# A change to a kernel

A Trainium2 kernel in raw Bass. Each change is traced through the code before it is run; then its result is given, and at the end why.

## The inputs

From the reference program:

~~~python
D_MODEL = 1024
BATCH = 1
SEQ = 256
DEPTH = 2
N_BRANCH = 5
BRANCH_W = D_MODEL // 4
HG_HEADS = 4
HG_DK = BRANCH_W // HG_HEADS
HG_CHUNK = 64
CONF_K = 31
SC_K = 3
AT_HEADS = 4
AT_KV_HEADS = 2
AT_HD = BRANCH_W // AT_HEADS
AT_BLOCK = 128
AT_WINDOW = 128
REL_BUCKETS = 32
REL_MAX_DIST = 128
MEM_LEN = 256
MEM_HEADS = 4
MEM_HD = BRANCH_W // MEM_HEADS
EPS = 1e-6
IN_COLS = (
    BRANCH_W, BRANCH_W, BRANCH_W, BRANCH_W, BRANCH_W,
    BRANCH_W, BRANCH_W, BRANCH_W,
    BRANCH_W, BRANCH_W, BRANCH_W, BRANCH_W,
    BRANCH_W, AT_KV_HEADS * AT_HD, AT_KV_HEADS * AT_HD, BRANCH_W,
    BRANCH_W, BRANCH_W,
)
IN_WIDTH = sum(IN_COLS)
F32 = jnp.float32
HEAD_DIM = 64
ROPE_THETA = 10000.0
Q_BLOCK = 128
LN_EPS = 1e-5
NSA_HEADS = 8
NSA_KV_HEADS = 2
NSA_GROUP = NSA_HEADS // NSA_KV_HEADS
CMP_BLOCK = 32
CMP_STRIDE = 16
CMP_HIDDEN = 2 * HEAD_DIM
SLC_BLOCK = 64
SLC_TOPN = 16
WINDOW = 512
FORCE_BONUS = 1.0e4
MOBA_HEADS = 8
MOBA_BLOCK = 256
MOBA_TOPK = 3
SB_HEADS = 16
def setup_inputs(seed=0):
    out = dict(first_inputs(seed))
    for name, value in second_inputs(seed + 1).items():
        if name != "x":
            out[name + "_2"] = value
    return out
def setup_inputs(seed=0):
    import zlib
    import numpy as np
    out = dict(_drawn_inputs(seed))
    spreads = {}
    factors = {'conf_ln_b': 4.198,
     'attn_sink': 50.099,
     'mem_norm': 4.721,
     'nsa_cmp_pos_k_2': 64.0,
     'nsa_cmp_pos_v_2': 42.163,
     'moe_b_grp_2': 21.747,
     'moe_b_rt_2': 25.899,
     'hg_lb_logits': 2.794,
     'conf_dw_b': 4.245,
     'conf_ln_g': 3.189,
     'hg_onorm': 2.695,
     'rel_bias': 3.022}
    for name, (base, spread) in spreads.items():
        noise = np.random.default_rng([zlib.crc32(name.encode()), seed]).standard_normal(out[name].shape)
        drawn = base * np.exp(spread * noise) if base else spread * noise
        out[name] = jnp.asarray(drawn.astype(out[name].dtype))
    for name, factor in factors.items():
        out[name] = (out[name] * factor).astype(out[name].dtype)
    return out
~~~

## The kernel

This version passes the check below. Parts that the changes do not touch are left out, as marked.

~~~python
import math
from contextlib import ExitStack
import numpy as np
import concourse.bass as bass
from concourse import mybir
F32 = mybir.dt.float32
F32R = mybir.dt.float32r
I32 = mybir.dt.int32
U32 = mybir.dt.uint32
ALU = mybir.AluOpType
ACT = mybir.ActivationFunctionType
AX_X = mybir.AxisListType.X
# ... lines 13 to 16 left out
RING = 3
# ... lines 18 to 39 left out
def build(nc, io, out_dram, stop=None):
    x_d, mem_d = io["x"], io["mem"]
    DEPTH, D = io["norm_pre"].shape
    S = x_d.shape[1]
    M = mem_d.shape[1]
    W = io["conf_ln_g"].shape[1]
    CONF_K, SC_K = io["conf_dw_w"].shape[1], io["sc_w"].shape[1]
    NBR = io["w_gate"].shape[1]
    AT_HEADS = io["attn_sink"].shape[1]
    REL_BUCKETS = io["rel_bias"].shape[0]
    T, KT, CT = S // P, D // P, W // P
    HD = 64
# ... lines 52 to 57 left out
    with ctx:
        sb = lambda name, shape, dt=F32: ctx.enter_context(nc.sbuf_tensor(name, shape, dt))
        sem = lambda name: ctx.enter_context(nc.semaphore(name))
# ... lines 61 to 76 left out
        early = sb("early", [P, 9 * P + T * S])
        ident, mean64 = early[:, 0:P], early[:, P:2 * P]
        dmask = early[:, 2 * P:9 * P].rearrange("p (i n) -> p i n", i=7)
        causal = early[:, 9 * P:9 * P + T * S].rearrange("p (t n) -> p t n", t=T)
        ones = sb("ones", [P, P])
        meanW = sb("meanW", [P, P])
# ... lines 83 to 103 left out
        rwH, rwL = (sb(name, [P, KT, io["moe_b_grp_2"].shape[1] + io["moe_w_gate_2"].shape[1]], F32R)
                    for name in ("rwH", "rwL"))
        n_exp = io["moe_w_gate_2"].shape[1]
# ... lines 107 to 114 left out
        ones_row = ones[:, 0:1].to_broadcast([P, S])
        banks = [ctx.enter_context(nc.psum_tensor(f"bank{i}", [P, 512], F32)) for i in range(8)]
        N_EXP, HID = io["moe_w_gate_2"].shape[1], io["moe_w_gate_2"].shape[3]
        N_GRP = io["moe_b_grp_2"].shape[1]
        GE = N_EXP // N_GRP
        NL = N_GRP + N_EXP
        CMP_BLOCK = io["nsa_cmp_pos_k_2"].shape[1]
# ... lines 122 to 169 left out
        filled = [sem(f"bank{i}_filled") for i in range(8)]
# ... lines 171 to 174 left out
        consts_made, rstd_ready, normed, memL_ready, tanh_ready, fe_ready, lnf_ready = map(
            sem, ("consts_made", "rstd_ready", "normed", "memL_ready", "tanh_ready", "fe_ready", "lnf_ready"))
# ... lines 177 to 196 left out
        items = {}
        turn = [0]
        def open_bank(pe, key, hold=False):
            b = turn[0]
            while b in held:
                b = (b + 1) % 8
            turn[0] = (b + 1) % 8
            if uses[b]:
                pe.wait_ge(emptied[b], uses[b])
            uses[b] += 1
            items[key] = (b, uses[b])
            if hold:
                held.add(b)
            return banks[b]
        def fills(key):
            held.discard(items[key][0])
            splits_by[key] = len(splits)
            return filled[items[key][0]], 1
        def filled_at(key):
            return filled[items[key][0]], items[key][1]
        def empties(key):
            return emptied[items[key][0]], 1
# ... lines 219 to 237 left out
            n = len(splits)
            splits.append(len(chunks))
            chunks.append((parts, last_item, n, width))
            pe.wait_ge(split_ready, n + 1)
            return wH[:, n % 2, :], wL[:, n % 2, :]
        def rows8(w, c0, n, at=0):
            return (at, n, w[:, c0:c0 + n].rearrange("(k p) n -> p k n", p=P))
        PROWS, n_plain = {}, 0
        for l in range(DEPTH):
            for name, n in (("npre", KT // CT), ("nmem", KT // CT), ("dw", CONF_K), ("dwb", 1), ("lng", 1), ("lnb", 1),
                            ("scw", SC_K), ("lb", 2), ("onorm", 1)):
                PROWS[name, l] = n_plain
                n_plain += n
        n_rows = n_plain + CMP_BLOCK // 2
        assert n_rows <= P and io["param_rows"].shape[0] == n_rows
        def pcol(name, j, r=0):
            return PC[:, j, PROWS[name] + r:PROWS[name] + r + 1]
        rel_d = nc.dram_tensor("rel_spread", (AT_HEADS, P, 512), F32, kind="Internal")
        block = ctx.enter_context(nc.Block())
        AKV = 13
        BR_HG, BR_CF, BR_SC, BR_AT, BR_MEM = range(5)
        ORDER = (BR_SC, BR_HG, BR_MEM, BR_AT, BR_CF)
        PRE = ("cb", "ca", "cz")
        FILL = (("sc", "sv"), ("sb",), ("sz", "mq"), ("mk",), ("mv", "mz"), ("aq",), ("ak",), ("az",),
                ("hz",))
        COL = dict(hq=0, hf=1, hb=2, hi=3, hz=4, ca=5, cb=6, cz=7, sb=8, sc=9, sv=10, sz=11, aq=12, az=14, mq=15,
                   mz=16)
        GATE_SEQ = [(n, j) for n in ORDER for j in range(NCH)]
        LEVELS = [128, 64, 32, 16, 8, 4, 2, 1, 0]
        ASTEPS = 2 * HEADS + 2
        TAPS = [(j, k) for j in range(CT) for k in range(CONF_K)]
        MEAN_AT, VAR_AT, CONF_AT = 7, 10, 12
        TAP_PLAN = [1] * (len(LEVELS) - 1) + [2] * ASTEPS
        TAP_PLAN += [-(-(len(TAPS) - sum(TAP_PLAN)) // MEAN_AT)] * MEAN_AT
        head_slot = lambda h: h // 2 + 2 * (h % 2)
        SOFT = [(kind, 2 * a + b) for a in range(NSA_H // 2) for kind in ("slc", "win") for b in range(2)]
        SOFT += [("moba", h) for h in range(MOBA_H)]
        comb = rt[:, 0:2 * N_EXP].rearrange("p (t e) -> p t e", t=T)
        def out_key(i):
            kind, h = SOFT[i]
            return ("fo", h // 2 + (NSA_H // 2 if kind == "moba" else 0))
        last_soft = {out_key(i): i for i in range(len(SOFT))}
        n_late = 4
        SHARED = (0, 3, 4)
        down_done, pads_made = map(sem, ("down_done", "pads_made"))
        n_x = 2 if stop == "block1" else 4 if stop == "moe0" else 2 + 2 * DEPTH
        @block.tensor
# ... lines 285 to 290 stand in the diff
                    if (first, second)[t] is not None:
                        eng.wait_ge((first, second)[t], nth(pe, (first, second)[t]))
                    for i in range(KT // 2):
                        for k in range(2):
                            last = nc.tensor.transpose(open_[i][:, k * S + t * P:k * S + (t + 1) * P],
                                                       src[:, t, (2 * i + k) * P:(2 * i + k + 1) * P], ident)
                        if t == T - 1:
                            last.then_inc(*fills((tag, i)))
            def transposed(tag):
                return [emptied_at((tag, i)) for i in range(KT // 2)]
            def columns(key, parts, token_major=False, width=CW, arrivals=None):
                w_h, w_l = (a.rearrange("p (k n) -> p k n", k=KT) for a in next_split(eng, parts, key, width))
                ps = open_bank(eng, key)
                for m in range(2):
                    for k in range(KT):
                        if arrivals and m == 0 and k % 2 == 0:
                            eng.wait_ge(*arrivals[k // 2])
                        if token_major:
                            terms = [(h[:, k, m * P:(m + 1) * P], w[:, k, 0:width])
                                     for h, w in ((hH, w_h), (hH, w_l), (hL, w_h))]
                        else:
                            terms = [(w[:, k, m * P:(m + 1) * P], h[:, k, :])
                                     for w, h in ((w_h, hH), (w_h, hL), (w_l, hH))]
                        for i, (a, b) in enumerate(terms):
                            last = mm(ps[:, m * CW:m * CW + (width if token_major else S)], a, b,
                                      start=k == 0 and i == 0, stop=k == KT - 1 and i == 2)
                last.then_inc(*fills(key))
            def keys_values(key_k, key_v, parts):
                w_h, w_l = (a.rearrange("p (k n) -> p k n", k=KT) for a in next_split(eng, parts, key_v))
                ps = open_bank(eng, key_k)
                for k in range(KT):
                    for i, (w, h) in enumerate(((w_h, hH), (w_h, hL), (w_l, hH))):
                        last = mm(ps[:, 0:S], w[:, k, 0:P], h[:, k, :], start=k == 0 and i == 0,
                                  stop=k == KT - 1 and i == 2)
                last.then_inc(*fills(key_k))
                ps = open_bank(eng, key_v)
                for m in range(T):
                    for k in range(KT):
                        for i, (h, w) in enumerate(((hH, w_h), (hH, w_l), (hL, w_h))):
                            last = mm(ps[:, m * CW:m * CW + P], h[:, k, m * P:(m + 1) * P], w[:, k, P:2 * P],
                                      start=k == 0 and i == 0, stop=k == KT - 1 and i == 2)
                last.then_inc(*fills(key_v))
            def memory_columns(key, parts, token_major):
                w = next_chunk(eng, parts, key).rearrange("p (k n) -> p k n", k=KT)
                ps = open_bank(eng, key)
                for m in range(2):
                    for k in range(KT):
                        a, b = (MT[:, k, m * P:(m + 1) * P], w[:, k, :]) if token_major else \
# ... lines 339 to 344 stand in the diff
            for j in range(CT):
                last = nc.tensor.transpose(ps[:, j * P:j * P + n_rows], PR[0:n_rows, j * P:(j + 1) * P],
# ... lines 347 to 353 stand in the diff
                        eng.wait_ge(memL_ready, nth(pe, memL_ready))
                        memory_columns((key, l), [rows8(w_kv, 0, W)], False)
                    elif key == "mv":
                        memory_columns((key, l), [rows8(w_kv, W, W)], True)
                    elif key == "ak":
                        keys_values(("ak", l), ("av", l), [rows8(w_in, c0, W)])
                    else:
                        columns((key, l), [rows8(w_in, COL[key] * W, W)], key == "hi", arrivals=arrivals)
                def gate(g):
                    n, j = GATE_SEQ[g]
                    columns(("gate", l, g), [rows8(io["w_gate"][l, n], j * CW, CW)])
                def level(i):
                    eng.wait_ge(level_ops, nth(pe, level_ops))
                    K_, Q_ = KL[i % 2], QL[i % 2]
                    both = [open_bank(eng, ("lev", l, i, par)) for par in range(2)]
                    for hh in range(2):
                        for q in range(2):
                            if LEVELS[i] == P:
                                s0, t0 = (P, 0) if q == 0 else (0, P)
                            else:
                                s0 = t0 = q * P
                            o = hh * S
                            for par in range(2):
                                r0 = par * HD
                                last = mm(both[par][:, (2 * hh + q) * P:(2 * hh + q + 1) * P],
                                          K_[r0:r0 + HD, o + s0:o + s0 + P], Q_[r0:r0 + HD, o + t0:o + t0 + P],
                                          start=True, stop=True)
                                if hh == 1 and q == 1:
                                    last.then_inc(*fills(("lev", l, i, par)))
                def att_qk(i):
                    kind, h = ("mem", i) if i < HEADS else ("win", i - HEADS)
                    if i == 0:
                        eng.wait_ge(*emptied_at(("mk", l)))
                        eng.wait_ge(*emptied_at(("mq", l)))
                    if i == HEADS:
                        eng.wait_ge(*emptied_at(("aq", l)))
                        eng.wait_ge(*emptied_at(("ak", l)))
                    ct = h // 2
                    q_, k_ = (mq, mk) if kind == "mem" else (aq, akd)
                    kt = ct if kind == "mem" else h // (AT_HEADS // 2)
                    both = [open_bank(eng, ("qk", l, i + a)) for a in range(2)]
                    for t in range(T):
                        for a in range(2):
                            r0 = a * HD
                            last = mm(both[a][:, t * S:(t + 1) * S],
                                      q_[r0:r0 + HD, ct * S + t * P:ct * S + (t + 1) * P],
                                      k_[r0:r0 + HD, kt * S:(kt + 1) * S], start=True, stop=True)
                            if t == T - 1:
                                last.then_inc(*fills(("qk", l, i + a)))
                def att_transpose(i):
                    eng.wait_ge(probs_ready, nth(pe, probs_ready))
                    key = ("pt", l, i)
                    ps = open_bank(eng, key)
                    for s in range(T):
                        for t in range(T):
                            last = nc.tensor.transpose(ps[:, s * S + t * P:s * S + (t + 1) * P],
                                                       L[:, i % 2, t, s * P:(s + 1) * P], ident)
                    last.then_inc(*fills(key))
                def att_pv(i):
# ... lines 413 to 415 left out
                    ps = open_bank(eng, key, hold=True) if h == 0 else banks[items[key][0]]
# ... lines 417 to 422 left out
                    for s in range(T):
                        for a in range(2):
                            v_ = MV[:, s, (h + a) * HD:(h + a + 1) * HD] if i < HEADS else \
                                AV[:, s, ct * HD:(ct + 1) * HD]
                            last = mm(ps[a * HD:(a + 1) * HD, ct * S:(ct + 1) * S], v_, PT[:, a, s, :],
# ... lines 428 to 446 left out
                ps = open_bank(eng, key)
                for ct in range(HEADS // 2):
                    for s in range(T):
                        for h in (2 * ct, 2 * ct + 1):
                            r0 = (h % 2) * HD
                            rhs = SC[:, head_slot(h), 1:4:2, :] if s == 0 else SC[:, head_slot(h), 0:3:2, :]
                            last = mm(ps[r0:r0 + HD, ct * S:(ct + 1) * S], HV[:, s, h * HD:(h + 1) * HD], rhs,
                                      start=s == 0, stop=s == T - 1)
                last.then_inc(*fills(key))
                if l == 0:
                    eng.wait_ge(rel_loaded, 32)
                    eng.wait_ge(consts_made, nth(pe, consts_made))
                    for h in range(AT_HEADS):
                        ps = open_bank(eng, ("rel", h))
                        mm(ps[:, :], relrow[0:REL_BUCKETS + 1, h:h + 1].to_broadcast([REL_BUCKETS + 1, P]), reltab,
                           start=True, stop=True).then_inc(*fills(("rel", h)))
                for i in range(ASTEPS):
# ... lines 464 to 467 left out
                    if i == 1:
                        eng.wait_ge(*emptied_at(("ho", l)))
                        key = ("hms", l)
                        ps = open_bank(eng, key)
                        mm(ps[:, :], mean64, KL[0], start=True, stop=True).then_inc(*fills(key))
# ... lines 473 to 477 left out
                for n in ORDER:
                    if n in (BR_MEM, BR_AT):
                        eng.wait_ge(*emptied_at(("pv", l, (BR_MEM, BR_AT).index(n))))
                    else:
                        eng.wait_ge(y_ready, nth(pe, y_ready))
                    b = l * NBR + g // NCH
                    eng.wait_ge(branch_loaded[b % 2], 16 * (b // 2 + 1))
                    wb = wb_slots[b % 2].rearrange("p (k n) -> p k n", k=CT)
                    for j in range(NCH):
                        key = ("br", l, g)
                        ps = open_bank(eng, key)
                        for m in range(2):
                            for k in range(CT):
                                last = mm(ps[:, m * S:(m + 1) * S], wb[:, k, (2 * j + m) * P:(2 * j + m + 1) * P],
                                          YT[:, n, k, :], start=k == 0, stop=k == CT - 1)
                        last.then_inc(*fills(key))
                        g += 1
                        if g + GSLOTS - 1 < len(GATE_SEQ):
                            gate(g + GSLOTS - 1)
                        if g == MEAN_AT:
                            eng.wait_ge(conv_ready, nth(pe, conv_ready))
                            key = ("cmean", l)
                            ps = open_bank(eng, key)
                            for j in range(CT):
                                last = mm(ps[:, 0:S], meanW[:, :], convc[:, j * S:(j + 1) * S], start=j == 0, stop=j == CT - 1)
                            last.then_inc(*fills(key))
                        if g == VAR_AT:
                            eng.wait_ge(cf_sq, nth(pe, cf_sq))
                            key = ("cvar", l)
                            ps = open_bank(eng, key)
                            for j in range(CT):
                                last = mm(ps[:, 0:S], meanW[:, :], QL[0][:, j * S:(j + 1) * S], start=j == 0,
                                          stop=j == CT - 1)
                            last.then_inc(*fills(key))
                for j in range(NCH):
                    columns(("out", l, j), [rows8(io["w_out"][l], j * CW, CW)], True,
                            arrivals=[(merged, nth(pe, merged)) for _ in range(NCH)] if j == 0 else None)
            if stop == "block1":
                return
            w_ab = io["ab_w_in_2"][0]
            HW_ = 2 * HD
            o_kc, o_vc, o_ks, o_vs, o_kw, o_vw = (NSA_H * HD + KV * HD * i for i in range(6))
            o_ga = NSA_H * HD + 6 * KV * HD
            o_qm = o_ga + 3 * NSA_H
            o_km, o_vm = o_qm + MOBA_H * HD, o_qm + 2 * MOBA_H * HD
            def turned(i):
                if i == 0:
                    eng.wait_ge(late_loaded, 16 * n_late)
                eng.wait_ge(*emptied_at(("rope", i)))
# ... lines 527 to 532 stand in the diff
            columns(("rope", 0), [rows8(w_ab, o_kc, CW)], arrivals=transposed(("xT", 0)))
            columns("ga", [rows8(w_ab, o_ga, 3 * NSA_H)], True, 3 * NSA_H)
            ropes = {1: 0, 2: CW, 3: o_ks, 4: o_kw, 5: o_qm, 6: o_qm + CW, 7: o_km, 8: o_km + CW}
            def compress(c):
                w1 = next_chunk(eng, [(0, None, io[("nsa_cmp_w1_k_2", "nsa_cmp_w1_v_2")[c]][0]
                                       .rearrange("(j p) n -> p j n", p=P))], ("cmp", c))
                w1 = w1.rearrange("p (j n) -> p j n", n=P)
                src = (KKc, VVc)[c].rearrange("p (h t) -> p h t", h=KV)
                if c == 0:
                    eng.wait_ge(roped, 1)
                else:
                    eng.wait_ge(*emptied_at(("rope", 0)))
                ps = open_bank(eng, ("cmp", c))
                nj = CMP_BLOCK // 2
                for j in range(nj):
                    mm(ps[:, 0:KV * NC_], w1[:, j, :],
                       src[:, :, 2 * j:2 * j + CMP_STRIDE * (NC_ - 1) + 1:CMP_STRIDE], start=j == 0, stop=j == nj - 1)
                for j in range(nj):
                    last = mm(ps[:, 32:33], w1[:, j, :], PC[:, c, n_plain + j:n_plain + j + 1],
                              start=j == 0, stop=j == nj - 1)
                last.then_inc(*fills(("cmp", c)))
            def second_layer(c):
                eng.wait_ge(gelu_done, nth(pe, gelu_done))
                if c == 0:
                    ps = open_bank(eng, "kcc")
                    mm(ps[:, 0:KV * NC_], w2k, gk[:, 0:KV * NC_], start=True, stop=True).then_inc(*fills("kcc"))
                else:
                    ps = open_bank(eng, "vcc")
                    for h in range(KV):
                        last = mm(ps[:, h * HD:(h + 1) * HD], GV[:, h * P:(h + 1) * P], w2v, start=True, stop=True)
                    last.then_inc(*fills("vcc"))
            for i, c0 in ropes.items():
                if i in SHARED:
                    keys_values(("rope", i), ("v", i), [rows8(w_ab, c0, CW)])
                else:
                    columns(("rope", i), [rows8(w_ab, c0, CW)])
                turned(i - 1)
                if i in (5, 6):
                    compress(i - 5)
                elif i in (7, 8):
                    second_layer(i - 7)
            for c in range(2):
                columns(("vm", c), [rows8(w_ab, o_vm + c * CW, CW)], True)
                if c == 0:
                    turned(len(ropes))
            eng.wait_ge(*emptied_at("kcc"))
            eng.wait_ge(roped, len(ropes) + 1)
            for par in range(2):
                ps = open_bank(eng, ("cl", par))
                r0 = par * HD
                for g in range(NSA_H // 2):
                    for t in range(T):
                        c = (2 * g + t) * 16
                        kv = g // 2
                        last = mm(ps[:, c:c + NC_], QA[r0:r0 + HD, g * S + t * P:g * S + (t + 1) * P],
                                  kcc[r0:r0 + HD, kv * NC_:(kv + 1) * NC_], start=True, stop=True)
                last.then_inc(*fills(("cl", par)))
            def full_qk(i):
# ... lines 591 to 595 left out
                both = [open_bank(eng, ("fq", i + b)) for b in range(2)]
                for t in range(T):
                    n = (t + 1) * P
                    for b in range(2):
                        r0 = b * HD
                        mm(both[b][:, t * S:t * S + n], q_[r0:r0 + HD, ct * S + t * P:ct * S + (t + 1) * P],
                           k_[r0:r0 + HD, kt * S:kt * S + n], start=True, stop=False)
                    for b in range(2):
                        last = mm(both[b][:, t * S + t * P:t * S + n], ident, causal[:, 0, 0:P], start=False, stop=True)
                        if t == T - 1:
                            last.then_inc(*fills(("fq", i + b)))
            def full_transpose(i):
                eng.wait_ge(probs_ready, nth(pe, probs_ready))
                a = att[i % 4].rearrange("p (t n) -> p t n", t=T)
                ps = open_bank(eng, ("fp", i))
                for s, t in ((0, 0), (0, 1), (1, 1)):
                    last = nc.tensor.transpose(ps[:, s * S + t * P:s * S + (t + 1) * P], a[:, t, s * P:(s + 1) * P],
                                               ident)
                last.then_inc(*fills(("fp", i)))
            def full_pv(i):
                kind, h = SOFT[i]
                pair = h // 2
                key = out_key(i)
                first = key not in items
                ps = open_bank(eng, key, hold=True) if first else banks[items[key][0]]
                if first and kind != "moba":
                    mm(ps[:, 0:S], VBD[:, (pair // 2) * S + (pair % 2) * P:(pair // 2) * S + (pair % 2 + 1) * P],
                       PCT[:, (pair // 2) * S:(pair // 2 + 1) * S], start=True, stop=False, skip_group_check=True)
                for b in range(2):
                    eng.wait_ge(*emptied_at(("fp", i + b)))
                for s in range(T):
                    for b in range(2):
                        if kind == "moba":
                            v_ = VM[:, s, (h + b) * HD:(h + b + 1) * HD]
                        else:
                            o = (HW_ if kind == "win" else 0) + (h // (NSA_H // KV)) * HD
                            v_ = VSW[:, s, o:o + HD]
                        last = mm(ps[b * HD:(b + 1) * HD, s * P:S], v_, attT[(i + b) % 4][:, s, s * P:S],
                                  start=kind == "moba" and s == 0, stop=s == T - 1, skip_group_check=True)
                if last_soft[key] == i + 1:
                    last.then_inc(*fills(key))
            for i in range(0, len(SOFT) + 4, 2):
                if i < len(SOFT):
                    full_qk(i)
                if i == 2:
                    eng.wait_ge(cl_ready, nth(pe, cl_ready))
                    ps = open_bank(eng, "pct")
                    for t in range(T):
                        for kv in range(KV):
                            last = nc.tensor.transpose(ps[:, kv * S + t * P:kv * S + (t + 1) * P],
                                                       LC[:, (t * KV + kv) * P:(t * KV + kv + 1) * P], ident)
                    last.then_inc(*fills("pct"))
                if 2 <= i < len(SOFT) + 2:
                    full_transpose(i - 2)
                    full_transpose(i - 1)
                if i == 4:
                    eng.wait_ge(*emptied_at("pct"))
                    eng.wait_ge(*emptied_at(("vm", 1)))
                    eng.wait_ge(*emptied_at("vcc"))
                if i >= 4:
                    full_pv(i - 4)
            for j in range(NCH):
# ... lines 658 to 663 stand in the diff
                for t in range(T):
                    for k in range(KT):
                        if t == 0 and k % 2 == 0:
                            eng.wait_ge(*transposed(("mT", l))[k // 2])
                        for i, (a, b) in enumerate(((hH, rwH), (hH, rwL), (hL, rwH))):
                            last = mm(ps[:, t * 32:t * 32 + NL], a[:, k, t * P:(t + 1) * P], b[:, k, :],
                                      start=k == 0 and i == 0, stop=k == KT - 1 and i == 2)
                last.then_inc(*fills(("rt", l)))
                wg, wu, wd = (io[n][l] for n in ("moe_w_gate_2", "moe_w_up_2", "moe_w_down_2"))
                acc = {}
                def up(e):
                    columns(("g", l, e), [rows8(wg[e], 0, HID)])
                    columns(("u", l, e), [rows8(wu[e], 0, HID)])
                def down(e):
                    end = ("acc", l, T - 1, 1) if e == N_EXP - 1 else ("down", l, e)
                    w_h, w_l = (a.rearrange("p (k n) -> p k n", k=CT) for a in next_split(
                        eng, [(0, None, wd[e].rearrange("(k p) n -> p k n", p=P))], end))
                    eng.wait_ge(h_ready, nth(pe, h_ready))
                    for t in range(T):
                        for half in range(2):
                            key = ("acc", l, t, half)
                            if e == 0:
                                acc[key] = open_bank(eng, key, hold=True)
                            for k in range(CT):
                                for i, (a, w) in enumerate(((0, w_h), (0, w_l), (1, w_h))):
                                    last = mm(acc[key][:, :], hidR[:, e % 2, a, k * S + t * P:k * S + (t + 1) * P],
                                              w[:, k, half * 512:(half + 1) * 512],
                                              start=e == 0 and k == 0 and i == 0,
                                              stop=e == N_EXP - 1 and k == CT - 1 and i == 2)
                            if e == N_EXP - 1:
                                last.then_inc(*fills(key))
                    if e < N_EXP - 1:
                        last.then_inc(down_done, 1)
                        ends[end] = down_done, own(down_done)
                up(0)
                columns(("g", l, 1), [rows8(wg[1], 0, HID)])
                eng.wait_ge(combine_ready, nth(pe, combine_ready))
                ps = open_bank(eng, ("ct", l))
                for t in range(T):
                    last = nc.tensor.transpose(ps[0:N_EXP, t * P:(t + 1) * P], comb[:, t, :], ident)
                last.then_inc(*fills(("ct", l)))
                columns(("u", l, 1), [rows8(wu[1], 0, HID)])
                eng.wait_ge(com_split, nth(pe, com_split))
                for e in range(0, N_EXP, 2):
                    ps = open_bank(eng, ("cb", l, "moe", e))
                    for a in range(2):
                        row = identR[:, e + a:e + a + 1].to_broadcast([N_EXP, P])
                        mm(ps[:, a * S:(a + 1) * S], row, comR[:, 0, :], start=True, stop=False)
                        last = mm(ps[:, a * S:(a + 1) * S], row, comR[:, 1, :], start=False, stop=True)
                    last.then_inc(*fills(("cb", l, "moe", e)))
                for e in range(N_EXP):
                    down(e)
                    if e + 2 < N_EXP:
                        up(e + 2)
            moe(0)
# ... lines 719 to 724 stand in the diff
                columns(("sk", c), [rows8(w_sb, D + c * CW, CW)])
            for c in range(NCH):
                columns(("sv2", c), [rows8(w_sb, 2 * D + c * CW, CW)], True)
            def sb_qk(h):
                ct = h // 2
                if h % 4 == 0:
                    eng.wait_ge(*emptied_at(("sq", h // 4)))
                    eng.wait_ge(*emptied_at(("sk", h // 4)))
                both = [open_bank(eng, ("sz2", h + a)) for a in range(2)]
                for s in range(T):
                    for a in range(2):
                        r0 = a * HD
                        last = mm(both[a][:, s * S:(s + 1) * S], SKT[r0:r0 + HD, ct * S + s * P:ct * S + (s + 1) * P],
                                  SQT[r0:r0 + HD, ct * S:(ct + 1) * S], start=True, stop=True)
                        if s == T - 1:
                            last.then_inc(*fills(("sz2", h + a)))
            def sb_cum(h):
                eng.wait_ge(sp_ready, nth(pe, sp_ready))
                sp = spb[h % 4]
                ps = open_bank(eng, ("sc2", h))
                mm(ps[:, 0:S], tri, sp[:, 0:S], start=True, stop=False)
                mm(ps[:, 0:S], ones[:, :], sp[:, S:2 * S], start=False, stop=True)
                mm(ps[:, S:2 * S], tri, sp[:, S:2 * S], start=True, stop=True).then_inc(*fills(("sc2", h)))
            def sb_pv(h):
                for a in range(2):
                    eng.wait_ge(w_ready, nth(pe, w_ready))
                if h % 4 == 0:
                    eng.wait_ge(*emptied_at(("sv2", h // 4)))
                key = ("so", h // 2)
                ps = open_bank(eng, key)
                for s in range(T):
                    for a in range(2):
                        last = mm(ps[a * HD:(a + 1) * HD, 0:S], SV_[:, s, (h + a) * HD:(h + a + 1) * HD],
                                  sbw[(h + a) % 8][:, s * S:(s + 1) * S], start=s == 0, stop=s == T - 1)
                last.then_inc(*fills(key))
            for i in range(0, SB_H + 4, 2):
                if i < SB_H:
                    sb_qk(i)
                if 2 <= i < SB_H + 2:
                    sb_cum(i - 2)
                    sb_cum(i - 1)
                if i >= 4:
                    sb_pv(i - 4)
            for j in range(NCH):
                columns(("mix", 1, j), [rows8(io["sb_w_out_2"][0], j * CW, CW)], True,
                        arrivals=[(out_split, KT + 2 * i + 2) for i in range(KT // 2)] if j == 0 else None)
            moe(1)
        @block.sync
        def _(sp):
            sp.wait_ge(x_loaded, 16)
            for i, (parts, _, _, _) in enumerate(chunks):
                if i >= RING:
                    _, last_item, n, _ = chunks[i - RING]
# ... lines 778 to 781 left out
                for at, n, src in parts:
                    dst = ring[:, i % RING, :].rearrange("p (k n) -> p k n", k=src.shape[1])
# ... lines 784 to 791 left out
        def _(eng):
            po = {}
            g = nc.gpsimd
            for m, value in ((ones[:, :], 1.0), (meanW[:, :], 1.0 / W), (cst[:, 0:1], EPS), (cst[:, 1:2], 1.0),
# ... lines 796 to 798 left out
            g.memset(relrow[REL_BUCKETS:REL_BUCKETS + 1, :], 1.0).then_inc(consts_made, 1)
# ... lines 800 to 836 left out
            for i in range(2 * DEPTH):
# ... lines 838 to 842 left out
                for a in range(2):
                    eng.dma_start(gain[:, a, :], io[f"ln_{kind}_{'gb'[a]}_2"][l].partition_broadcast(P))\
                        .then_inc(gain_loaded, 16)
        @block.scalar
        def _(eng):
# ... lines 848 to 853 left out
            eng.dma_start(early[:, :], io["const_early"]).then_inc(early_loaded, 16)
# ... lines 855 to 865 left out
            def copy_out(key, dst, width=512, scale=1.0, part=P):
                eng.wait_ge(*filled_at(key))
                ps = banks[items[key][0]]
                act(dst, ps[0:part, 0:width], ACT.Copy, scale=scale).then_inc(*empties(key))
# ... lines 870 to 886 left out
            eng.wait_ge(consts_made, nth(ac, consts_made))
            tiles = lambda a: a.rearrange("p (t a) s -> p t (a s)", t=T)
            for l in range(DEPTH):
# ... lines 890 to 892 left out
                if l == 0:
                    eng.wait_ge(*filled_at("params"))
                    ps = banks[items["params"][0]]
                    act(PC[:, :, 0:n_rows], ps[:, 0:CT * P].rearrange("p (j r) -> p j r", j=CT)[:, :, 0:n_rows],
                        ACT.Copy).then_inc(*empties("params"))
# ... lines 898 to 904 left out
                for d_, key in enumerate(("hf", "hb")):
                    eng.wait_ge(*filled_at((key, l)))
                    ps = banks[items[(key, l)][0]]
                    act(E2[:, d_, :], ps[:, :], ACT.Tanh, scale=0.5).then_inc(*empties((key, l)))
# ... lines 909 to 914 left out
                def projected(key):
# ... lines 916 to 918 left out
                    elif key == "cb":
                        eng.wait_ge(*filled_at((key, l)))
                        ps = banks[items[(key, l)][0]]
                        act(convc, ps[:, :], ACT.Tanh, scale=0.5).then_inc(*empties((key, l)))
                    elif key == "ak":
# ... lines 924 to 929 left out
                        ins.then_inc(*empties(("ak", l)))
                        eng.wait_ge(*filled_at(("av", l)))
                        ps = banks[items[("av", l)][0]]
                        act(AV[:, :, :], ps[:, :].rearrange("p (t n) -> p t n", t=T)[:, :, 0:2 * HD],
                            ACT.Copy).then_inc(*empties(("av", l)))
# ... lines 935 to 937 left out
                def gate(g):
# ... lines 939 to 946 left out
                    act(gates[:, n % GSLOTS, :], ps[:, :], ACT.Tanh, scale=0.5).then_inc(*empties(("gate", l, g)))
# ... lines 948 to 980 left out
                act(KL[0], ps[:, :], ACT.Square).then_inc(*empties(("ho", l)))
# ... lines 982 to 985 left out
                for i in range(ASTEPS):
                    if i < 2 * HEADS:
# ... lines 988 to 1000 left out
                        if i < HEADS:
                            ins.then_inc(*empties(("qk", l, i)))
# ... lines 1003 to 1007 left out
                    if i == 1:
# ... lines 1009 to 1011 left out
                        act(KL[0], ps[:, :], ACT.Ln, bias=cst[:, 0:1]).then_inc(*empties(("hms", l)))
# ... lines 1013 to 1027 left out
                act(QL[0][:, 0:S], ps[:, 0:S], ACT.Ln, bias=cst[:, 0:1]).then_inc(*empties(("cvar", l)))
# ... lines 1029 to 1039 left out
                for j in range(NCH):
# ... lines 1041 to 1049 left out
                    ins.then_inc(*empties(("out", l, j)))
# ... lines 1051 to 1089 left out
            ins.then_inc(*empties(("rope", 0)))
            eng.wait_ge(*filled_at("ga"))
            ps = banks[items["ga"][0]]
            act(GA, ps[:, :].rearrange("p (t n) -> p t n", t=T)[:, :, 0:3 * NSA_H], ACT.Tanh, scale=0.5).then_inc(*empties("ga"))
# ... lines 1094 to 1101 left out
            def spread_values():
# ... lines 1103 to 1110 left out
                ins.then_inc(*empties("vcc"))
            for i in range(1, 9):
# ... lines 1113 to 1116 left out
                if i in SHARED:
                    eng.wait_ge(*filled_at(("v", i)))
                    ps = banks[items[("v", i)][0]]
                    act(VSW[:, :, (i - 3) * P:(i - 2) * P], ps[:, :].rearrange("p (t n) -> p t n", t=T)[:, :, 0:P],
                        ACT.Copy).then_inc(*empties(("v", i)))
# ... lines 1122 to 1127 left out
            for c in range(2):
                eng.wait_ge(*filled_at(("vm", c)))
                ps = banks[items[("vm", c)][0]]
                act(VM[:, :, c * CW:(c + 1) * CW], ps[:, :].rearrange("p (t n) -> p t n", t=T), ACT.Copy).then_inc(*empties(("vm", c)))
            def soft_exps(i):
# ... lines 1133 to 1140 left out
                ins.then_inc(*empties(("fq", i)))
            for i in range(len(SOFT) + 3):
# ... lines 1143 to 1150 left out
                if 2 <= i < len(SOFT) + 2:
# ... lines 1152 to 1156 left out
                    act(dst[:, S + P:2 * S], ps[:, S + P:2 * S], ACT.Copy).then_inc(*empties(("fp", i - 2)))
# ... lines 1158 to 1195 left out
            for c in range(NCH):
                eng.wait_ge(*filled_at(("sv2", c)))
                ps = banks[items[("sv2", c)][0]]
                act(SV_[:, :, c * CW:(c + 1) * CW], ps[:, :].rearrange("p (t n) -> p t n", t=T), ACT.Copy).then_inc(*empties(("sv2", c)))
# ... lines 1200 to 1222 left out
        def _(eng):
# ... lines 1224 to 1226 left out
            def split_for(key, ahead=1):
                upto = min(len(splits), (splits_by[key] if key else 0) + ahead)
                for n in range(done_splits[0], upto):
                    _, _, _, width = chunks[splits[n]]
# ... lines 1231 to 1239 left out
            def low_parts(tag, name=None, l=0):
                for i in range(KT // 2):
# ... lines 1242 to 1250 left out
                    ins.then_inc(*empties((tag, i)))
# ... lines 1252 to 1266 left out
            def silu_bank(key, dst):
# ... lines 1268 to 1272 left out
                stt(dst, dst, 1.0, ps[:, :], ALU.add, ALU.mult).then_inc(*empties(key))
            flat = lambda a: a.rearrange("p c n -> p (c n)")
            eng.wait_ge(x_loaded, 16)
            eng.wait_ge(consts_made, nth(ve, consts_made))
# ... lines 1277 to 1312 left out
            for l in range(DEPTH):
# ... lines 1314 to 1340 left out
                def projected(key):
# ... lines 1342 to 1345 left out
                    elif key == "ca":
# ... lines 1347 to 1349 left out
                        tt(convs[:, :, CONF_K // 2:CONF_K // 2 + S], tiles3(ps[:, :]), tiles3(convc),
                           ALU.mult).then_inc(*empties((key, l)))
                        split_for((key, l))
                        eng.wait_ge(*emptied_at((key, l)))
                    elif key == "sv":
# ... lines 1355 to 1359 left out
                        tt(scw[:, :, 1:1 + S], tiles3(ps[:, :]), tiles3(sct), ALU.mult).then_inc(*empties((key, l)))
# ... lines 1361 to 1427 left out
                def level_scores(i):
                    h = LEVELS[i]
                    for par in range(2):
# ... lines 1431 to 1443 left out
                        ins.then_inc(*empties(("lev", l, i, par)))
                        split_for(("lev", l, i, par))
                        eng.wait_ge(*emptied_at(("lev", l, i, par)))
                def softmax_front(i):
# ... lines 1448 to 1454 left out
                    if i >= HEADS:
                        tt(Lx, ps[:, :].rearrange("p (t n) -> p t n", t=T), relb[:, i - HEADS], ALU.add).then_inc(*empties(("qk", l, i)))
# ... lines 1457 to 1498 left out
                for i in range(ASTEPS):
# ... lines 1500 to 1515 left out
                    if i in (HEADS + 1, 2 * HEADS + 1):
# ... lines 1517 to 1521 left out
                        stt(y, y, 0.5, ps[:, :], ALU.mult, ALU.mult).then_inc(*empties(("pv", l, a)))
# ... lines 1523 to 1525 left out
                def conformer_centre():
# ... lines 1527 to 1529 left out
                    tt(cc, cc, ps[:, 0:S].unsqueeze(1).to_broadcast([P, CT, S]), ALU.subtract)\
                        .then_inc(*empties(("cmean", l)))
# ... lines 1532 to 1550 left out
                for g, (n, j) in enumerate(GATE_SEQ):
# ... lines 1552 to 1565 left out
                    stt(dst if first else tmp, gs, 1.0, ps[:, :], ALU.add, ALU.mult).then_inc(*empties(("br", l, g)))
# ... lines 1567 to 1590 left out
            def layer_norm(sources, n):
                for key, t0, t1, c0, c1 in sources:
# ... lines 1593 to 1597 left out
                    stt(b, a, ALPHA, src, ALU.mult, ALU.add).then_inc(*empties(key))
# ... lines 1599 to 1657 left out
            def gelu(c):
# ... lines 1659 to 1665 left out
                ts(u, ps[:, 0:n], cmpb[:, c:c + 1], None, ALU.add).then_inc(*empties(("cmp", c)))
# ... lines 1667 to 1687 left out
            for i, dst in enumerate(dsts):
# ... lines 1689 to 1699 left out
                tt(part(spare), part(ps), sin.unsqueeze(1).to_broadcast([P, nc_, S]), ALU.mult).then_inc(*empties(("rot", i)))
# ... lines 1701 to 1746 left out
            for par in range(2):
# ... lines 1748 to 1757 left out
                ins.then_inc(*empties(("cl", par)))
# ... lines 1759 to 1792 left out
            def moe(l):
# ... lines 1794 to 1819 left out
                tt(R, ps[:, 0:64].rearrange("p (t n) -> p t n", t=T)[:, :, 0:NL],
                            rbias[:, l, :].unsqueeze(1).to_broadcast([P, T, NL]), ALU.add).then_inc(*empties(("rt", l)))
# ... lines 1822 to 1862 left out
                if l == 0:
                    v.tensor_copy(identR[:, :], ident[0:N_EXP, 0:N_EXP]).then_inc(ve_done, 1)
# ... lines 1865 to 1868 left out
                for e in range(N_EXP):
# ... lines 1870 to 1875 left out
                    stt(h, h, 1.0, ps[:, :], ALU.add, ALU.mult).then_inc(*empties(("g", l, e)))
# ... lines 1877 to 1881 left out
                    tt(h, h, ps[:, :], ALU.mult).then_inc(*empties(("u", l, e)))
# ... lines 1883 to 1900 left out
            for i in range(SB_H + 3):
                if i >= 3:
# ... lines 1903 to 1906 left out
                    tt(sbw[h % 8], sbw[h % 8], ps[:, :], ALU.subtract).then_inc(*empties(("sc2", h)))
                    split_for(("sc2", h))
                    eng.wait_ge(*emptied_at(("sc2", h)))
                if i < SB_H:
# ... lines 1911 to 1914 left out
                    tt(a, ps[:, :].rearrange("p (t n) -> p t n", t=T), sbmask, ALU.add).then_inc(*empties(("sz2", i)))
# ... lines 1916 to 1928 left out
def shape_constants(HD, T, S, N_BUCKETS, CMP_BLOCK, CMP_STRIDE, N_EXP):
# ... lines 1930 to 1932 left out
    early = [p == c, (p // HD == c // HD) / HD]
    early += [p // (1 << i) == c // (1 << i) for i in range(7)]
    early += [np.where(P * t + p[:, :, None] >= q, 0.0, NEG)]
# ... lines 1936 to 1947 left out
    return flat(early), flat(late), rel.astype(np.float32)
# ... lines 1949 to 1954 left out
def packed(inputs):
    arrays = {name: np.ascontiguousarray(inputs[name]) for name in _INS}
    D, W = arrays["x"].shape[2], arrays["conf_ln_g"].shape[1]
    rows = []
    for l in range(arrays["norm_pre"].shape[0]):
        rows += [arrays["norm_pre"][l].reshape(-1, W), arrays["mem_norm"][l].reshape(-1, W), arrays["conf_dw_w"][l],
                 arrays["conf_dw_b"][l:l + 1], arrays["conf_ln_g"][l:l + 1], arrays["conf_ln_b"][l:l + 1],
                 arrays["sc_w"][l], arrays["hg_lb_logits"][l],
                 np.tile(arrays["hg_onorm"][l:l + 1], (1, W // arrays["hg_onorm"].shape[1]))]
# ... lines 1964 to 1967 left out
    router = np.concatenate([grp, rt.transpose(0, 2, 1, 3).reshape(grp.shape[0], D, -1)], 2)
    router = router.reshape(router.shape[0], D // P, P, -1).transpose(2, 0, 1, 3)
    arrays["late_weights"] = np.concatenate([k, k, v, router.reshape(P, -1)], 1)
    arrays["router_bias"] = np.concatenate([arrays["moe_b_grp_2"],
                                            arrays["moe_b_rt_2"].reshape(grp.shape[0], -1)], 1).reshape(-1)
    HD, S, n_exp = arrays["hg_onorm"].shape[1], arrays["x"].shape[1], arrays["moe_w_gate_2"].shape[1]
    c = shape_constants(HD, S // P, S, arrays["rel_bias"].shape[0], arrays["nsa_cmp_pos_k_2"].shape[1], 16, n_exp)
    arrays["const_early"], arrays["const_late"], arrays["const_rel"] = c
    return {k: np.ascontiguousarray(a) for k, a in arrays.items()}
def kernel(**inputs):
# ... lines 1978 to 1981 left out
    for name, a in packed(inputs).items():
        arrays[f"in_{name}"] = a
        io[name] = nc.dram_tensor(f"in_{name}", a.shape, mybir.dt.from_np(a.dtype), kind="ExternalInput").ap()
    out = nc.dram_tensor("out", inputs["x"].shape, F32, kind="ExternalOutput").ap()
# ... lines 1986 to 1988 left out
~~~

## The check

Each version is built for the chip and then run in the instruction-level simulator with its race detector on. The run must end, and the outputs must be finite and agree with the reference within bounds. A version can fail by a data race, a semaphore race, a deadlock, NaN or inf, wrong values, a read of memory that it has not written, or a refusal by the build. The simulator fills memory that was never written with NaN and refuses most reads of bytes that still belong to an earlier tile. The race detector takes semaphore waits and drains, with what follows from them, as order. Queue order serves between TensorE's matmuls and transposes, except in the row-tile case below; on another engine it does not order a compute instruction's write after an earlier compute instruction's read, whatever the distance. It also counts as data races, when nothing orders them, two engines on one PSUM bank and 32-partition quadrant, reads included; two matmuls from different row tiles of one tiling mode into one bank and quadrant; and two Pool instructions in which different Q7 cores both read or both write the same 16 partitions, the cores being counted from each operand's start partition. A wait on an engine's compute instruction covers its earlier compute instructions. Most reads of SBUF or PSUM bytes last written under another tensor's name are refused, padding included.

## Change 1, to the kernel above

~~~diff
--- before.py
+++ after.py
@@ -285,6 +285,14 @@
         def _(eng):
             pe = {}
             mm = nc.tensor.matmul
+            warmed = [0]
+            def keep_busy(n, a, b):
+                key = ("busy", warmed[0])
+                warmed[0] += 1
+                ps = open_bank(eng, key)
+                for _ in range(n):
+                    last = mm(ps[:, 0:b.shape[1]], a, b, start=True, stop=True)
+                last.then_inc(*empties(key))
             def transposes(tag, src, first=None, second=None):
                 open_ = [open_bank(eng, (tag, i), hold=True) for i in range(KT // 2)]
                 for t in range(T):
@@ -339,6 +347,8 @@
                             (w[:, k, m * P:(m + 1) * P], MT[:, k, :])
                         last = mm(ps[:, m * CW:(m + 1) * CW], a, b, start=k == 0, stop=k == KT - 1)
                 last.then_inc(*fills(key))
+            eng.wait_ge(consts_made, 1)
+            keep_busy(40, ones[:, :], meanW[:, :])
             eng.wait_ge(small_loaded, 16)
             eng.wait_ge(early_loaded, 16)
             ps = open_bank(eng, "params")
@@ -347,7 +357,11 @@
                                            ident[0:n_rows, 0:n_rows])
             last.then_inc(*fills("params"))
             for l in range(DEPTH):
+                if l:
+                    keep_busy(9, ident, early[:, 0:512])
                 transposes(("hT", l), XN, half_normed, normed)
+                if l == 0:
+                    keep_busy(5, ident, early[:, 0:512])
                 def project(key, arrivals=None):
                     w_in, w_kv, c0 = io["w_in"][l], io["w_mem_kv"][l], AKV * W
                     if key == "mk":
@@ -527,6 +541,7 @@
                 ps = open_bank(eng, ("rot", i))
                 n = S if i in SHARED else 2 * S
                 mm(ps[:, 0:n], rot, raw[i % 2][:, 0:n], start=True, stop=True).then_inc(*fills(("rot", i)))
+            keep_busy(5, ident, early[:, 0:512])
             eng.wait_ge(x_ready, nth(pe, x_ready))
             eng.wait_ge(x_half, nth(pe, x_half))
             transposes(("xT", 0), X, x_half, x_ready)
@@ -658,6 +673,7 @@
                 columns(("mix", 0, j), [rows8(io["ab_w_out_2"][0], j * CW, CW)], True,
                         arrivals=[(out_split, 2 * i + 2) for i in range(KT // 2)] if j == 0 else None)
             def moe(l):
+                keep_busy(5, ident, early[:, 0:512])
                 transposes(("mT", l), X, x_half, x_ready)
                 eng.wait_ge(rw_split, nth(pe, rw_split))
                 ps = open_bank(eng, ("rt", l))
@@ -719,6 +735,7 @@
             if stop == "moe0":
                 return
             w_sb = io["sb_w_in_2"][0]
+            keep_busy(6, ident, early[:, 0:512])
             transposes(("xT", 1), X, x_half, x_ready)
             for c in range(NCH):
                 columns(("sq", c), [rows8(w_sb, c * CW, CW)], arrivals=transposed(("xT", 1)) if c == 0 else None)
~~~

### Trace

1. The hunks in order.
- Hunk 1 adds `warmed` and `keep_busy(n, a, b)` in the tensor block. It opens a bank under key `("busy", k)`, issues n matmuls into `ps[:, 0:b.shape[1]]`, and attaches `empties(key)` to the last.
- Hunk 2 adds `eng.wait_ge(consts_made, 1)` and `keep_busy(40, ones[:, :], meanW[:, :])` before the `small_loaded` and `early_loaded` waits, so before the `"params"` bank.
- Hunk 3 adds 9 matmuls before `transposes(("hT", l), ...)` when l is 1, and 5 after it when l is 0, with `ident` and `early[:, 0:512]`.
- Hunk 4 adds 5 matmuls before the `x_ready` waits of `("xT", 0)`.
- Hunk 5 adds 5 at the head of each `moe(l)`.
- Hunk 6 adds 6 before `transposes(("xT", 1), ...)`.
- All touch the eight PSUM banks, `turn`, `uses`, `items` and the `emptied` semaphores.

2. Operands of hunk 2. `ones` and `meanW` are `[P, P]` F32 tensors, and the output is 128 fp32 columns, 512 bytes, inside one 2 KiB bank. Pool writes them in its memset loop, and the memset of `relrow` that follows carries `.then_inc(consts_made, 1)`. A wait on that instruction covers Pool's earlier ones, so `consts_made >= 1` orders the writes of `ones` and `meanW` before the read. The later `nth(pe, consts_made)` in layer 0 keeps its own count in `pe`. The body of `nth` is left out, but a literal 1 here does not touch `pe`.

3. Operands of hunks 3 to 6. `early` has 9 * 128 + 2 * 256 = 1664 columns, so `early[:, 0:512]` is inside it and covers `ident`, `mean64` and two slices of `dmask`. All lie under the name `early`, written by the ScalarE-issued DMA with `.then_inc(early_loaded, 16)`. TensorE has waited `early_loaded, 16` before `"params"`, ahead of every such call. The output is 512 fp32 columns, exactly one bank. That is legal for one matmul. No printed line writes `early` again.

4. Matmul flags and bank sharing. Each busy matmul has `start=True, stop=True`, so it overwrites. They all use 128 rows and 128 columns, thus one row tile, and the Trainium skill states that matmuls complete in program order. Could a busy matmul hit a bank that another engine still reads? `open_bank` skips `held` banks and does `pe.wait_ge(emptied[b], uses[b])` for a used bank, so the former reader has finished. The bank access itself is ordered.

5. Held banks. Hunk 3's second call comes after `transposes(("hT", 0), ...)`, whose four banks are opened with `hold=True`. Each is released in `fills` when its last transpose is built (`held.discard`). The busy call takes the next bank in turn, so no held bank is lost. In the other hunks `keep_busy` leaves nothing in `held`, as it calls `open_bank` without hold.

6. The counts kept per bank. `open_bank` does `uses[b] += 1` and `items[key] = (b, uses[b])`. A producer normally attaches `fills(key)`, which is `filled[b], 1`. A consumer waits `filled_at(key)`, which is `filled[items[key][0]], items[key][1]`, that is `filled[b] >= uses` at that opening. It then attaches `empties(key)`, `emptied[b], 1`. So two counts must each rise once per use of the bank. Does `keep_busy` raise both? Its only increment is `last.then_inc(*empties(key))`. It raises `emptied[b]` and leaves `filled[b]` alone, while `uses[b]` has gone up. The question is what later uses of that bank then wait for.

7. First trips by hand, with `turn = [0]` and KT = 1024 / 128 = 8.
- `("busy", 0)`: bank 0, `uses[0] = 1`. After 40 matmuls `emptied[0] = 1`, `filled[0] = 0`.
- `"params"`: bank 1, `uses[1] = 1`; its fill makes `filled[1] = 1`. ScalarE waits `filled[1] >= 1`, which is met.
- `("hT", 0)`: four banks 2, 3, 4, 5, each with use 1; each fill gives 1 and the reader waits for 1.
- `("busy", 1)`: bank 6, `uses[6] = 1`, `emptied[6] = 1`, `filled[6] = 0`.
- The first projection opens bank 7, use 1: fill 1, wait 1.
- The next key opens bank 0. `uses[0]` is 1, so TensorE waits `emptied[0] >= 1`, which the busy matmul has met. `uses[0]` becomes 2 and `items[key] = (0, 2)`. Its fill makes `filled[0] = 1`.
- The reader of that key executes a wait for `filled[0] >= 2`. The semaphore stands at 1.

The exact key is settled in left-out lines, but the printed projection readers (`hf`, `hb`, `cb`) all wait through `filled_at`.

8. Can a later increment rescue that wait? The next increment of `filled[0]` comes only from the third use of bank 0. Opening it does `pe.wait_ge(emptied[0], 2)`. `emptied[0]` is at 1 and the second increment is the `empties(key)` of the very reader that is stuck on `filled[0] >= 2`. The reader waits for TensorE and TensorE waits for the reader. No printed increment of `filled` other than `fills` exists, and the other engines only raise `emptied`.

9. Does the wait become too weak anywhere, so that a race comes first? The missing increment makes every `filled_at` on a busy bank stricter than the number reached, never looser. Before the stall, `emptied[0]` and `emptied[6]` have one increment each, by TensorE's own matmul, and the wait for 1 has only that one to meet it. No reader passes early on bank 0 or 6.

10. The remaining places. Bank 6 has the same gap: its second use waits for `filled[6] >= 2` against a value of 1. At l = 1 the 9-matmul call, and the calls before `("xT", 0)`, in `moe(0)` and `moe(1)`, and before `("xT", 1)`, each widen the gap by one on another bank. The run does not get so far.

11. Weighing. The operands are written before they are read, the shapes fit a bank, and bank reuse is ordered. The one fault is that `keep_busy` counts a use and an emptying but no filling. The reader of bank 0's second use waits for 2 where only 1 can arrive, on every schedule, early in layer 0. The forecast is a hang: the readers stall, TensorE then stalls on `emptied[0]`, and the run cannot end.

Verdict before the run: it deadlocks (chance of passing: 3 in 100).

### Result

The version deadlocked.

~~~text
DeadlockException: Deadlock detected!
simulate(): machine quiescent with 11 timeline(s) still parked — deadlock:
  Core 0: DVE waits for ACT, ACT waits for PE, PE waits for DVE.
  Core 0: DVE is stuck at I-13689 (TensorScalarPtr, kernel.py:1340): bank0_emptied (Sem108) is 1 and must be >= 2. ACT I-12321 (Activation, kernel.py:925) would add 1, but ACT is stuck at it; 53 more instructions would add to it.
  Core 0: ACT is stuck at I-12321 (Activation, kernel.py:925): bank0_filled (Sem100) is 1 and must be >= 2. PE I-491 (Matmult, kernel.py:303) would add 1, but comes 211 instructions after I-274, where PE is stuck; 52 more instructions would add to it.
  Core 0: PE is stuck at I-274 (EventSemaphore, just before kernel.py:323): split_ready (Sem178) is 3 and must be >= 4. DVE I-13699 (TensorTensor, kernel.py:1255) would add 1, but comes 5 instructions after I-13689, where DVE is stuck; 206 more instructions would add to it.
  Core 0: PL is stuck at I-12226 (EventSemaphore, just before kernel.py:
~~~

## Trying a fix

Steps 6 to 8 found it: `bank0_filled` is 1, ACT I-12321 needs 2, because `keep_busy` raises `uses` and `emptied` but never `filled`. DVE and PE queue behind ACT. The repair supplies one `fills(key)` per call, inside `keep_busy`, covering all its callers.

~~~diff
--- before.py
+++ after.py
@@ -291,6 +291,8 @@
                 warmed[0] += 1
                 ps = open_bank(eng, key)
-                for _ in range(n):
+                for i in range(n):
                     last = mm(ps[:, 0:b.shape[1]], a, b, start=True, stop=True)
+                    if i == 0:
+                        last.then_inc(*fills(key))
                 last.then_inc(*empties(key))
             def transposes(tag, src, first=None, second=None):
~~~

Every call has at least 5 matmuls, so the first raises `filled[b]` and the last `emptied[b]`, one each per use. The opening wait puts both after the former reader, and matmuls complete in order, so neither semaphore should race. The bank stays ordered by `emptied`. Two risks remain that the hang hid: the shifted bank rotation, and a left-out write into the `dmask` part of `early`, which late calls still read. Passing is more likely than not. Chance of passing: 77 in 100.

The patched version passed the check.

The run confirms the cause and the forecast: the patched version passed the check (it was not run on a chip). The patch cures the fault: each `keep_busy` call now raises `filled[b]` and `emptied[b]` once, at no cost in order or in the busy matmuls. As all calls share the helper, no other place needs mending. The forecast's write into `dmask` was a guess at left-out lines. The run tested all hunks together, none alone.

## Why change 1 failed

The deciding rule is in the kernel's code: each `uses` step needs one `filled` and one `emptied` increment, because `filled_at` and `open_bank` compare both semaphores with the use number. Before the change, the printed users of a bank kept the pair: the producer's `fills(key)` and the reader's `empties(key)`. A chip would hang too, since the same semaphore counts can never be met.

The trace in hindsight. The forecast was right. Step 6 decided it, and step 7's bank walk recounts correctly.

Step 8 closes the cycle on the wrong wait: "TensorE waits for the reader". TensorE is stuck on `split_ready`, 3 against 4, which VectorE should raise; it is VectorE that waits for `emptied[0] >= 2`. Step 11 repeats this: "TensorE then stalls on `emptied[0]`". TensorE never reaches the third use of bank 0.

Step 10's "on another bank" rests on no turn count, and the failing run did not reach those later calls. Step 7 left the key open because of left-out lines, and its conclusion did not need it.

To carry over. When a helper takes a bank from a ring with per-use counters, check that every semaphore that later users of that bank compare with the use count is raised for that use too, the filled one as well as the emptied one, even if nobody reads its result.
